# A change to a kernel

A Trainium2 kernel in raw Bass. Each change is traced through the code before it is run; then its result is given, and at the end why.

## The inputs

From the reference program:

~~~python
D_MODEL = 1024
BATCH = 1
SEQ = 256
DEPTH = 2
DEC_BATCH = 8
DEC_SEQ = 8
PAST_LEN = 2048
PAGE_SIZE = 128
N_META = 16
GDN_HEADS = 4
GDN_DK = 128
GDN_DV = 128
GDN_QK_W = GDN_HEADS * GDN_DK
GDN_V_W = GDN_HEADS * GDN_DV
GDN_CONV = 4
GDN_CONV_CH = 2 * GDN_QK_W + GDN_V_W
CHUNK = 64
SC_CH = D_MODEL - GDN_V_W
SC_CONV = 3
D_FF = 2816
NORM_EPS = 1e-6
L2_EPS = 1e-6
OFF_Q = 0
OFF_K = OFF_Q + GDN_QK_W
OFF_V = OFF_K + GDN_QK_W
OFF_Z = OFF_V + GDN_V_W
OFF_BETA = OFF_Z + GDN_V_W
OFF_A = OFF_BETA + GDN_HEADS
OFF_B = OFF_A + GDN_HEADS
OFF_C = OFF_B + SC_CH
OFF_H = OFF_C + SC_CH
PROJ_W = OFF_H + SC_CH
kernel_name = "hymba_gdn_shortconv_macaron_step"
_drawn_inputs = setup_inputs
def setup_inputs(seed: int = 0) -> dict:
    key = jax.random.key(seed)
    ks = jax.random.split(key, 20)
    nrm = jax.random.normal
    dt = jnp.exp(jax.random.uniform(ks[9], (DEPTH, GDN_HEADS), minval=math.log(1e-3), maxval=math.log(1e-1)))
    return {
        "x_prompt": nrm(ks[0], (BATCH, SEQ, D_MODEL), jnp.float32),
        "x_sample": nrm(ks[1], (DEC_BATCH, DEC_SEQ, D_MODEL), jnp.float32),
        "state_gdn": 0.1 * nrm(ks[2], (DEPTH, DEC_BATCH, GDN_HEADS, GDN_DK, GDN_DV), jnp.float32),
        "cache_gdn_conv": nrm(ks[3], (DEPTH, DEC_BATCH, GDN_CONV - 1, GDN_CONV_CH), jnp.float32),
        "cache_sconv": nrm(ks[4], (DEPTH, DEC_BATCH, SC_CONV - 1, SC_CH), jnp.float32),
        "meta_tokens": nrm(ks[5], (N_META, D_MODEL), jnp.float32),
        "w_in": nrm(ks[6], (DEPTH, D_MODEL, PROJ_W), jnp.float32) * D_MODEL ** -0.5,
        "w_out": nrm(ks[7], (DEPTH, D_MODEL, D_MODEL), jnp.float32) * D_MODEL ** -0.5,
        "conv_gdn": nrm(ks[8], (DEPTH, GDN_CONV, GDN_CONV_CH), jnp.float32) * GDN_CONV ** -0.5,
        "conv_sc": nrm(ks[10], (DEPTH, SC_CONV, SC_CH), jnp.float32) * SC_CONV ** -0.5,
        "a_log": jnp.log(jax.random.uniform(ks[11], (DEPTH, GDN_HEADS), minval=1.0, maxval=16.0)),
        "dt_bias": dt + jnp.log(-jnp.expm1(-dt)),
        "gdn_norm": 1.0 + 0.01 * nrm(ks[12], (DEPTH, GDN_DV), jnp.float32),
        "norm_gains": 1.0 + 0.01 * nrm(ks[13], (DEPTH, 6, D_MODEL), jnp.float32),
        "ffn1_gate": nrm(ks[14], (DEPTH, D_MODEL, D_FF), jnp.float32) * D_MODEL ** -0.5,
        "ffn1_up": nrm(ks[15], (DEPTH, D_MODEL, D_FF), jnp.float32) * D_MODEL ** -0.5,
        "ffn1_down": nrm(ks[16], (DEPTH, D_FF, D_MODEL), jnp.float32) * D_FF ** -0.5,
        "ffn2_gate": nrm(ks[17], (DEPTH, D_MODEL, D_FF), jnp.float32) * D_MODEL ** -0.5,
        "ffn2_up": nrm(ks[18], (DEPTH, D_MODEL, D_FF), jnp.float32) * D_MODEL ** -0.5,
        "ffn2_down": nrm(ks[19], (DEPTH, D_FF, D_MODEL), jnp.float32) * D_FF ** -0.5,
    }
def setup_inputs(seed=0):
    import zlib
    import numpy as np
    out = dict(_drawn_inputs(seed))
    spreads = {}
    factors = {}
    for name, (base, spread) in spreads.items():
        noise = np.random.default_rng([zlib.crc32(name.encode()), seed]).standard_normal(out[name].shape)
        drawn = base * np.exp(spread * noise) if base else spread * noise
        out[name] = jnp.asarray(drawn.astype(out[name].dtype))
    for name, factor in factors.items():
        out[name] = (out[name] * factor).astype(out[name].dtype)
    return out
~~~

## The kernel

This version passes the check below. Parts that the changes do not touch are left out, as marked.

~~~python
import itertools
from contextlib import ExitStack
import numpy as np
import concourse.bass as bass
from concourse import mybir
F32 = mybir.dt.float32
F32R = mybir.dt.float32r
ALU = mybir.AluOpType
ACT = mybir.ActivationFunctionType
AXIS = mybir.AxisListType
P = 128
DEPTH = 2
D_MODEL = 1024
KT = D_MODEL // P
HEADS = 4
N_PROMPT, N_META = 256, 16
SEQS, SEQ_T = 8, 8
N_SAMPLE = SEQS * SEQ_T
# ... lines 19 to 21 left out
C_TILE = 2
# ... lines 23 to 33 left out
G_LEN, S_LEN = G_SEQ0 + SEQS * G_STEP, S_SEQ0 + SEQS * S_STEP
N_UP, N_DOWN, N_IN, N_OUT = FT, 2 * KT, 14, 4
# ... lines 36 to 54 left out
SMALL_MASKS = ["pair", "ident", "lv2", "lv4", "lv8", "lv8_meta", "lv16"]
LEVELS = {0: [2, 4, 8, 16, 32, 64], 1: [2, 4, 8, 16, 32, 64], 2: [2, 4, 8]}
ORDER = [2, 0, 1]
PARTS = 3
PART_KT = [(0, 3), (3, 6), (6, KT)]
LAG = 2
PER_SLOT = 2
NO_PRODUCTS = ("unit", "nt", "o_inv", "o_low", "spread", "key_hi", "key_lo", "key_twin", "val_hi", "val_lo", "val_twin", "mirror", "place", "o_scale")
# ... lines 63 to 69 stand in the diff
for n in range(4):
    TILES += [("c", n), ("h", n)]
TILE_OF = {tile: i for i, tile in enumerate(TILES)}
HALVED = {c for c in range(CHUNKS) if not any(at <= c < at + N_DOWN for at in AT_DOWN)}
PIECE = list(itertools.accumulate([2 if c in HALVED else 1 for c in range(CHUNKS)], initial=0))
def end_of_chunk(c):
    if c < AT_IN:
# ... lines 77 to 82 left out
def delta_stages():
    after = {("kst",): [(("vt", C_TILE), LAG)]}
    for n, t in enumerate(ORDER):
# ... lines 86 to 89 left out
        for m in levels:
            after["x", t, m] = [(("nt", t), 1) if m == 2 else (("y", t, m // 2), LAG)]
            if m == SQUARE:
                after["place", t] = [(("mirror", t, m // 2), 1)]
            if m == 2 * SQUARE:
                after["x", t, m].append((("place", t), 1))
                after["yt", t, m] = [(("x", t, m), LAG)]
                continue
            after["y", t, m] = [(("x", t, m), LAG)]
# ... lines 99 to 106 left out
        read = ("ks", t) if n > 0 else ("kst",)
# ... lines 108 to 118 left out
    for half in range(2):
# ... lines 120 to 126 left out
    for k, (h, half) in enumerate(pairs):
# ... lines 128 to 137 left out
def mixer_steps():
# ... lines 139 to 141 left out
    slot_work = [[] for _ in range(end)]
# ... lines 143 to 155 left out
    for i in range(2 * HEADS):
# ... lines 157 to 159 left out
        slot_work[rows_at[i]].append(("sq_sum", i))
        if i + 2 < 2 * HEADS and rows_at[i] >= (conv_at[i + 2] + 2 if i + 2 in conv_at else 0):
            slot_work[rows_at[i]].append(("sq", i + 2))
            sq_at[i + 2] = rows_at[i]
    for i, at in conv_at.items():
        slot_work[at] += [("tap", tile[i]), ("conv", tile[i])]
        slot_work[at + 1].append(("silu", tile[i]))
        if i < 2 * HEADS and sq_at[i] > rows_at[i - 2]:
            slot_work[sq_at[i]].append(("sq", i))
    scores_at = rows_at[2 * HEADS - 1] + 1
    slot_work[scores_at].append(("norms",))
    for n, t in enumerate(ORDER):
        slot_work[scores_at + 2 * n].append(("qk", t))
        slot_work[scores_at + 2 * n + 1].append(("kk", t))
    for i in range(QKV_T + 4, tiles - 1):
        if (i - QKV_T - 8) % 2:
            slot_work[(i + 1 - first) * PARTS] += [("tap", i), ("conv", i)]
    for n in range(4):
        at = (TILE_OF["z", n] + 1 - first) * PARTS
        slot_work[max(at, gates_at + 4)].append(("silu", TILE_OF["z", n]))
    silu_end = conv_at[QKV_T - 1] + 1
    slot_work[silu_end + 1].append(("key_norms",))
    for i in range(first, tiles - 1):
        if i % 2:
            at = (i + 1 - first) * PARTS
            slot_work[at].insert(0, ("hi", i // 2, 0))
# ... lines 186 to 193 stand in the diff
    after = delta_stages()
    followers = {name: [] for name in after}
    for name, before in after.items():
        for other, lag in before:
# ... lines 198 to 204 stand in the diff
        return max([path(other) + max(lag, 1) for other, lag in followers[name]], default=0)
    left = sorted(after, key=lambda name: -path(name))
    at = {}
    def fill(now):
        chosen, products = [], 0
        for name in list(left):
            if products + (name[0] not in NO_PRODUCTS) <= PER_SLOT and now >= earliest.get(name, 0) and \
                    all(other in at and at[other] + lag <= now for other, lag in after[name]):
                chosen.append([name])
# ... lines 214 to 218 left out
    for now in range(end):
        i, p = first + now // PARTS, now % PARTS
        steps.append(("part", i, p))
        if p == PARTS - 1:
            steps.append(("evac", i))
        fillers = fill(now)
        ahead = [work for work in fillers[:1] if work[0][0] not in BEHIND]
        steps += sum(ahead, []) + slot_work[now] + sum(fillers[len(ahead):], [])
    now, tail = end, [("finish",)]
    while left:
        assert now < end + 20
        steps += sum(fill(now), [])
        if tail:
            steps.append(tail.pop())
        now += 1
    steps += tail + [("out_o", 0), ("out_o", 1), ("out_o", 2), ("out", 0), ("out", 1), ("out_o", 3)]
    return steps + [("out", m) for m in range(2, KT)]
# ... lines 236 to 242 stand in the diff
    for step in mixer_steps():
        if step[0] in EVACUATED_BY and step != ("o", C_TILE):
            order.append(step)
            engine = EVACUATED_BY[step[0]]
            left_psum[step] = (engine, n[engine])
            n[engine] += 1
    return order, left_psum, n
class Signal:
    def __init__(self, sem, per_layer=0, by=1):
        self.sem, self.per, self.by = sem, per_layer, by
    def at(self, n, layer=0):
        return (layer * self.per + n + 1) * self.by
class Chain:
    def __init__(self, engine, sem):
        self.engine, self.sem, self.n = engine, sem, 0
    def step(self, ins):
        ins.then_inc(self.sem, 1)
        self.n += 1
        self.engine.wait_ge(self.sem, self.n)
def decoder_trunk(nc, io):
    ctx = ExitStack()
    with ctx:
# ... lines 265 to 273 left out
        def sb(name, shape, dt=F32):
            return place(name, shape, dt, region(size(shape)))
        def stack(at, *specs):
            out = []
            for name, shape, dt in specs:
                out.append(place(name, shape, dt, at))
                at += (size(shape) + 31) // 32 * 32
            return out, at
        X = sb("X", [P, KT, T])
        XH = sb("XH", [P, KT, TP], F32R)
        XL = sb("XL", [P, KT, TP], F32R)
# ... lines 285 to 287 left out
        WH = [sb(f"WH{i}", [P, A_LEN], F32R) for i in range(SLOTS)]
        W8R = sb("W8R", [P, KT * 8])
        W8X = sb("W8X", [P, KT, 4 * HEADS], F32R)
        SEQ_S = sb("SEQ_S", [P, SEQS, HEADS, P])
        PR_S = sb("PR_S", [P, HEADS, P])
        PAR_ALL = sb("PAR_ALL", [P, DEPTH, N_PAR])
        HALF_G = sb("HALF_G", [P, DEPTH, 2, KT])
        EPSC = sb("EPSC", [P, 2])
        HIST_G = sb("HIST_G", [P, DEPTH, QKV_T, SEQS, G_HIST])
        HIST_S = sb("HIST_S", [P, DEPTH, 4, SEQS, S_HIST])
# ... lines 298 to 303 stand in the diff
        sq_at = region(3 * TP * 4)
        (SQX0, SQX1, ACCY), sq_end = stack(sq_at, ("SQX0", [P, TP], F32), ("SQX1", [P, TP], F32), ("ACCY", [P, TP], F32))
        (XM0, XM1), xm_end = stack(sq_at, ("XM0", [P, HEADS, P], F32), ("XM1", [P, HEADS, P], F32))
        SQX = [SQX0, SQX1]
        assert xm_end <= sq_end - (TP - T) * 4
        SQY = [sb(f"SQY{i}", [P, TP]) for i in range(2)]
        ACCX = sb("ACCX", [P, TP])
        TMP = [sb(f"TMP{i}", [P, T]) for i in range(2)]
        RC = sb("RC", [P, 4, TT])
        NEW_G = sb("NEW_G", [P, QKV_T, 1 + SEQS, G_HIST])
        NEW_S = sb("NEW_S", [P, 4, 1 + SEQS, S_HIST])
        TOK = sb("TOK", [P, 16, TT, HEADS])
        B8 = sb("B8", [P, TT, 2 * HEADS])
        NEG_A = sb("NEG_A", [P, DEPTH, HEADS])
        SEQ_EL = sb("SEQ_EL", [P, HEADS, SEQS + 1])
        SEQ_GB = sb("SEQ_GB", [P, HEADS, SEQS + 1])
        SSQ = sb("SSQ", [P, TT, 2 * HEADS])
# ... lines 321 to 324 left out
        (EXT,), at = stack(e_end - size([P, 2 * HEADS, G_LEN]), ("EXT", [P, QKV_T, G_LEN], F32))
        (OH, _, OL), _ = stack(at, ("OH", [P, HEADS, TP], F32R), ("OV", [P, HEADS, TP], F32),
                                  ("OL", [P, HEADS, TP], F32R))
        (QKV, UEXT, ZS, BY, QKM), at = stack(
            at, ("QKV", [P, QKV_T, TP], F32), ("UEXT", [P, 4, S_LEN], F32), ("ZS", [P, HEADS, T], F32),
            ("BY", [P, 4, T], F32), ("QKM", [P, TT, HEADS, P], F32))
# ... lines 331 to 348 left out
        (VS, CV0, CV1, RB2), at = stack(g_at, ("VS", [P, TT, HEADS, P], F32), ("CV0", [P, G_LEN], F32),
                                   ("CV1", [P, G_LEN], F32), ("RB2", [P, T], F32))
# ... lines 351 to 356 left out
        (DA, EGB, KST), at = stack(y_at, ("DA", [P, TT, HEADS, P], F32), ("EGB", [P, HEADS, P], F32),
                                   ("KST", [P, HEADS, P], F32))
# ... lines 359 to 365 left out
        NVP = DA
        PS = ctx.enter_context(nc.psum_tensor("PS", [P, 8, 512], F32))
        GROUP_ORDER, LEFT_PSUM, N_EVAC = delta_groups()
        GROUP_INDEX = {name: n for n, name in enumerate(GROUP_ORDER)}
        def sig(name, per, by=1):
            return Signal(ctx.enter_context(nc.semaphore(name)), per, by)
        def sem(name):
            return ctx.enter_context(nc.semaphore(name))
# ... lines 374 to 377 left out
        y_done = sig("y_done", KT // 2)
        raw_in = [[sig(f"raw_in{i}_{half}", 0, 16) for half in range(2)] for i in range(SLOTS)]
        w8_in, states_in = sig("w8_in", 1, 16), sig("states_in", 1, 16)
        w8_hi, w8_lo = sig("w8_hi", 1), sig("w8_lo", 1)
        split_hi, split_lo = sig("split_hi", PIECE[-1]), sig("split_lo", PIECE[-1])
        products, first_cols = sig("products", PRODUCTS), sig("first_cols", 2)
        x_hi, x_lo, x_sq, x_new = (sig(n, 3 * KT) for n in ("x_hi", "x_lo", "x_sq", "x_new"))
        y_copied, y_sq, y_scaled = (sig(n, 3 * KT) for n in ("y_copied", "y_sq", "y_scaled"))
        x_acc, y_acc = sig("x_acc", 3), sig("y_acc", 3 * (KT - 1))
        x_cols, x_root, x_inv, x_rows, x_rb = (sig(n, 3) for n in ("x_cols", "x_root", "x_inv", "x_rows", "x_rb"))
        y_cols, y_root, y_inv, y_rows = (sig(n, 3) for n in ("y_cols", "y_root", "y_inv", "y_rows"))
        gate_scaled, up_scaled, silu_done, h_full, h_hi, h_lo = (
            sig(n, 2 * FT) for n in ("gate_scaled", "up_scaled", "silu_done", "h_full", "h_hi", "h_lo"))
        hist_set = sig("hist_set", 1)
        proj_read = sig("proj_read", 2 * N_IN)
        tap0, conv_done = sig("tap0", QKV_T + 4), sig("conv_done", QKV_T)
        act_out = sig("act_out", QKV_T + 4)
        qk_sq, sq_summed = sig("qk_sq", 2 * HEADS), sig("sq_summed", 2 * HEADS)
# ... lines 396 to 402 stand in the diff
        to_act, to_dve = sig("to_act", 3 + TT), sig("to_dve", 1 + TT)
        gate_g = sig("gate_g", 1)
        dd_raw, dd_exp = sig("dd_raw", TT), sig("dd_exp", TT)
        pair_set, turned = sig("pair_set", TT), sig("turned", TT)
        mirrored = sig("mirrored", sum(m < SQUARE for levels in LEVELS.values() for m in levels))
        inverse_blank, placed = sig("inverse_blank", 1), sig("placed", C_TILE)
        filled = sig("filled", len(GROUP_ORDER))
        evac = {"dve": sig("evac_dve", N_EVAC["dve"]), "act": sig("evac_act", N_EVAC["act"])}
        kst_zero = sig("kst_zero", 1)
        seq_spread = sig("seq_spread", 2 * HEADS)
        key_hi, key_lo, key_twin = sig("key_hi", 2), sig("key_lo", 2), sig("key_twin", 2)
        val_hi, val_lo, val_twin = sig("val_hi", 2), sig("val_lo", 2), sig("val_twin", 2)
        o_inv, o_full, o_scaled = sig("o_inv", TT), sig("o_full", 1), sig("o_scaled", C_TILE)
        states_out, hist_out = sig("states_out", 2, 16), sig("hist_out", 2, 16)
        out_sem = sem("out_sem")
        chain_dve, chain_act = sem("chain_dve"), sem("chain_act")
        def mask(name, width=P):
            return MK[:, MASKS.index(name), 0:width]
# ... lines 421 to 428 left out
        def bank(i):
            return PS[:, i, :]
        def heads_bank(name):
            return PS[:, 5 + GROUP_INDEX[name] % 3, :].rearrange("p (h n) -> p h n", h=HEADS)
# ... lines 433 to 445 left out
        P16 = PS[:, 4, 0:48].rearrange("p (t c) -> p t c", t=TT)
        CUM = PS[:, 5 + GROUP_INDEX["cum",] % 3, :]
# ... lines 448 to 450 left out
        QK_COLS = PS[:, 4, 48:72].rearrange("p (t c) -> p t c", t=TT)
        O_COLS = PS[:, 4, 72:72 + HEADS]
        Y_COLS, X_COLS = PS[:, 7, 400:400 + TT], PS[:, 6, 400:400 + TT]
        Y_ROWS, X_ROWS = PS[:, 7, 0:TP], PS[:, 6, 0:TP]
        (BETA, G, GC, EG, NEG_EG, KTS, EL, NK, CK, WQ, RO, T0, T1, T2, T3, T4) = (TOK[:, i, :, :] for i in range(16))
        def qT(cols):
            return QKV[:, 0:HEADS, cols]
        def kT(cols):
            return QKV[:, HEADS:2 * HEADS, cols]
        def vT(cols):
            return QKV[:, 2 * HEADS:3 * HEADS, cols]
        def tcols(t):
            return slice(t * P, (t + 1) * P)
# ... lines 464 to 467 left out
            return PAR_ALL[:, layer, at:at + 1]
        def proj_bank(i):
            return i if i < 4 else 7 if i == 4 else (i - 5) % 3
        def up_bank(c, half):
            return 2 * (c % 3) + half
        def down_bank(m):
            return 2 + m % 4
# ... lines 475 to 481 stand in the diff
        def quad(n):
            return slice(n * QUAD, (n + 1) * QUAD)
        KEY_HI, KEY_LO = [(0, 1), (0, 1)], [(2, 3), (2, 3)]
        VAL_HI, VAL_LO = [(0, 2), (1, 3)], [(1, 3), (0, 2)]
        SILUS = [TILES[step[1]] for step in STEPS if step[0] == "silu"]
        program = ctx.enter_context(nc.Block())
        def slot_of(layer, c):
# ... lines 489 to 495 left out
        def piece(c, half):
            return slice(half * A_LEN // 2, (half + 1) * A_LEN // 2) if c in HALVED else slice(0, chunk_length(c))
# ... lines 498 to 502 left out
        def tokens(f):
            return T if f < 2 * DEPTH - 1 else N_PROMPT + N_SAMPLE
        def mixed(layer):
            return T if layer < DEPTH - 1 else N_PROMPT + N_SAMPLE
        def tile_tokens(layer, i):
            return mixed(layer) if TILES[i][0] in ("z", "b") else T
        def silu_of(kind, n, layer):
            return act_out.at(SILUS.index((kind, n)), layer)
# ... lines 511 to 515 left out
        def _(sp):
# ... lines 517 to 524 left out
            def load_half(layer, c, half):
                slot, cols = slot_of(layer, c), piece(c, half)
                sp.dma_start(RAW[slot][:, cols], source(layer, c)[:, cols]).then_inc(raw_in[slot][half].sem, 16)
            def load(layer, c):
                if (layer, c) >= (0, SLOTS):
                    old = ahead(layer, c, -SLOTS) if c >= SLOTS else (layer - 1, c - SLOTS + CHUNKS)
                    if old[1] in LAST_BUT_ONE:
                        sp.wait_ge(first_cols.sem, first_cols.at(LAST_BUT_ONE.index(old[1]), old[0]))
# ... lines 533 to 552 left out
            for layer in range(DEPTH):
                for c in range(CHUNKS):
# ... lines 555 to 567 left out
                    if c == 8:
                        if layer > 0:
                            sp.wait_ge(states_out.sem, states_out.at(1, layer - 1))
                        sp.dma_start(SEQ_S[:, :, :, :], io["states"][layer]).then_inc(states_in.sem, 16)
                    if (layer, c) >= (0, SLOTS):
                        load(layer, c)
            for g in range(KT // 2):
                sp.wait_ge(y_done.sem, y_done.at(g))
                own = slice(2 * g, 2 * g + 2)
                sp.dma_start(io["y"][:, own, :], X[:, own, 0:N_PROMPT + N_SAMPLE]).then_inc(out_sem, 16)
            sp.wait_ge(out_sem, 16 * KT // 2)
        @program.gpsimd
        def _(pool):
# ... lines 581 to 586 left out
            for layer in range(DEPTH):
# ... lines 588 to 597 left out
                pool.memset(KST[:, :, :], 0.0).then_inc(kst_zero.sem, 1)
                if layer > 0:
                    pool.wait_ge(hist_out.sem, hist_out.at(1, layer - 1))
                for step in STEPS:
                    what, t = step[0], step[-1]
                    if what == "evac" and TILES[t][0] == "qkv":
                        n = TILES[t][1]
                        pool.wait_ge(proj_read.sem, proj_read.at(t, layer))
# ... lines 606 to 619 left out
                    elif what == "evac" and TILES[t][0] == "h":
                        n = TILES[t][1]
                        pool.wait_ge(proj_read.sem, proj_read.at(t, layer))
# ... lines 623 to 631 left out
                pool.dma_start(io["state_s"][layer], SEQ_S[:, :, :, :]).then_inc(states_out.sem, 16)
# ... lines 633 to 635 left out
        def _(act):
            ch = Chain(act, chain_act)
            def split_high(layer, c, half):
                if layer == DEPTH:
                    return
                slot, cols = slot_of(layer, c), piece(c, half)
                act.wait_ge(*landed(layer, c, half))
                act.activation(WH[slot][:, cols], RAW[slot][:, cols], ACT.Copy).then_inc(split_hi.sem, 1)
# ... lines 644 to 647 left out
            def x_high(layer, j, m):
# ... lines 649 to 655 left out
                act.activation(XH[:, m, 0:T], X[:, m, :], ACT.Copy, scale=gain(layer, j, 0, m)).then_inc(x_hi.sem, 1)
            def x_square(layer, j, m):
                act.activation(SQ8[:, m, :], X[:, m, :], ACT.Square).then_inc(x_sq.sem, 1)
# ... lines 659 to 678 left out
            def out_tile(layer, j, m, b, n, done, ps, acc_value):
# ... lines 680 to 682 left out
                act.activation(SQY[b][:, 0:n], ps[:, 0:n], ACT.Square).then_inc(y_sq.sem, 1)
                scale = gain(layer, j, 1, m) if (layer, j) == (DEPTH - 1, 2) else 1.0
                act.activation(hidden(Y, m, n), ps[:, 0:n], ACT.Copy, scale=scale).then_inc(y_copied.sem, 1)
# ... lines 686 to 693 left out
            def ffn(layer, s):
                j, n = 2 * s, tokens(2 * layer + s)
                act.preload_act_table(ACT.Silu)
                def up_tile(c, k):
# ... lines 698 to 700 left out
                    act.activation(hidden(HH, c, n), HF[k][:, 0:n], ACT.Copy).then_inc(h_hi.sem, 1)
# ... lines 702 to 716 left out
            def tap0_of(layer, i):
# ... lines 718 to 720 left out
                act.wait_ge(proj_read.sem, proj_read.at(i, layer))
# ... lines 722 to 734 left out
            def silu(layer, i):
                kind, n = TILES[i]
                if kind == "z":
                    act.wait_ge(proj_read.sem, proj_read.at(i, layer))
                    act.activation(ZS[:, n, 0:mixed(layer)], ZS[:, n, 0:mixed(layer)], ACT.Silu).then_inc(act_out.sem, 1)
                elif kind == "qkv":
# ... lines 741 to 744 left out
                    act.activation(seqs(QKV[:, n, N_PROMPT:N_PROMPT + N_SAMPLE]),
                                   seqs(cv[:, G_SEQ0:])[:, :, 0:SEQ_T], ACT.Silu).then_inc(act_out.sem, 1)
            def evacuated(ins):
                ins.then_inc(evac["act"].sem, 1)
            def group(name, layer):
                act.wait_ge(filled.sem, filled.at(GROUP_INDEX[name], layer))
                return heads_bank(name)
# ... lines 752 to 756 left out
            def mixer(layer):
                act.preload_act_table(ACT.Exp)
                for step in STEPS:
# ... lines 760 to 766 left out
                    elif what == "sq":
# ... lines 768 to 770 left out
                        act.activation(SQX[t % 2][:, :], QKV[:, t, :], ACT.Square).then_inc(qk_sq.sem, 1)
# ... lines 772 to 782 left out
                    elif what == "cum":
                        act.wait_ge(filled.sem, filled.at(GROUP_INDEX[step], layer))
# ... lines 785 to 799 left out
                    elif what == "kt":
                        act.wait_ge(evac["act"].sem, evac["act"].at(LEFT_PSUM["cum",][1], layer))
                        if t != C_TILE:
                            act.wait_ge(filled.sem, filled.at(GROUP_INDEX["x", t, LEVELS[t][-1]], layer))
                        scaled_copy(KTL[:, t, :, :], step, layer, KTS[:, t, :])
                    elif what == "place":
                        act.wait_ge(inverse_blank.sem, inverse_blank.at(0, layer))
                        act.wait_ge(mirrored.sem, mirrored.at(NTH["mirror", t, SQUARE // 2], layer))
                        for b in range(2):
                            act.activation(N64[t][block(b), :, block(b)], NB[t][block(b), :, :], ACT.Copy)
                        for b in (3, 2, 1, 0):
                            ins = act.activation(MI[block(b), t, :, block(b)], MB[t][block(b), :, :], ACT.Copy)
                        ins.then_inc(placed.sem, 1)
                    elif what == "key_hi":
                        if t == 0:
                            act.wait_ge(filled.sem, filled.at(GROUP_INDEX["y", C_TILE, LEVELS[C_TILE][-1]], layer))
                        else:
                            act.wait_ge(filled.sem, filled.at(GROUP_INDEX["kst",], layer))
                        act.wait_ge(evac["act"].sem, evac["act"].at(LEFT_PSUM["kt", C_TILE][1], layer))
                        for q in sorted(KEY_HI[t], key=lambda q: q != t):
                            ins = act.activation(KSP[t][quad(q), :, :], KTL[quad(t), C_TILE, :, :], ACT.Copy)
                        ins.then_inc(key_hi.sem, 1)
                    elif what == "key_twin":
                        act.wait_ge(key_lo.sem, key_lo.at(NTH["key_lo", t], layer))
                        one, two = KEY_LO[t]
                        act.activation(KSP[t][quad(two), :, :], KSP[t][quad(one), :, :].bitcast(F32),
                                       ACT.Copy).then_inc(key_twin.sem, 1)
                    elif what == "val_hi":
                        act.wait_ge(evac["dve"].sem, evac["dve"].at(LEFT_PSUM["nv", C_TILE][1], layer))
                        for q in VAL_HI[t]:
                            ins = act.activation(VSP[t][quad(q), :, :], NVP[quad(t), C_TILE, :, :], ACT.Copy)
                        ins.then_inc(val_hi.sem, 1)
                    elif what == "val_twin":
                        act.wait_ge(val_lo.sem, val_lo.at(NTH["val_lo", t], layer))
# ... lines 834 to 847 stand in the diff
                    elif what == "o_cols":
                        act.wait_ge(to_act.sem, to_act.at(3 + NTH[step], layer))
                        act.activation(T1[:, t, :], T0[:, t, :], ACT.Sqrt).then_inc(to_dve.sem, 1)
                    elif what == "o_scale":
                        act.wait_ge(o_inv.sem, o_inv.at(NTH["o_inv", t], layer))
                        own = kT(tcols(t))
                        for h in range(HEADS):
                            ins = act.activation(own[:, h, :], own[:, h, :], ACT.Copy, scale=RO[:, t, h:h + 1])
                        ins.then_inc(o_scaled.sem, 1)
                    elif what == "rob":
# ... lines 858 to 861 left out
                        cols = slice(t * P, min((t + 1) * P, mixed(layer)))
                        act.activation(OH[:, :, cols], kT(cols), ACT.Copy).then_inc(o_hi.sem, 1)
                    elif what == "finish":
# ... lines 865 to 868 left out
                        act.activation(XH[:, HEADS:KT - 1, 0:n], BY[:, 0:3, 0:n], ACT.Copy).then_inc(mix_hi.sem, 1)
                        act.wait_ge(mix_y.sem, mix_y.at(3, layer))
                        act.activation(XH[:, KT - 1, 0:n], BY[:, 3, 0:n], ACT.Copy).then_inc(mix_hi.sem, 1)
                    elif what == "out":
# ... lines 873 to 875 left out
                        out_tile(layer, 1, m, m % 2, mixed(layer), products.at(PR_OUT + m, layer), PS[:, OUT_BANK[m % 4], :],
# ... lines 877 to 898 left out
            for layer in range(DEPTH):
# ... lines 900 to 903 left out
                act.activation(W8X[:, :, 0:2 * HEADS], W8R[:, :].rearrange("p (k c) -> p k c", k=KT),
                               ACT.Copy).then_inc(w8_hi.sem, 1)
# ... lines 906 to 912 left out
        def _(dve):
            ch = Chain(dve, chain_dve)
            def split_low(layer, c, half):
                if layer == DEPTH:
                    return
                slot, cols = slot_of(layer, c), piece(c, half)
# ... lines 919 to 929 left out
            def x_sum(layer, j):
# ... lines 931 to 933 left out
                dve.tensor_tensor(ACCX[:, 0:T], SQ8[:, 0, :], SQ8[:, 1, :], ALU.add).then_inc(x_acc.sem, 1)
# ... lines 935 to 951 left out
            def boundary(layer, j):
# ... lines 953 to 964 left out
                def add(m):
                    dve.wait_ge(y_scaled.sem, y_scaled.at(j * KT + m, layer))
                    dve.tensor_tensor(X[:, m, 0:n], X[:, m, 0:n], TMP[m % 2][:, 0:n], ALU.add).then_inc(x_new.sem, 1)
                if nxt[0] == DEPTH:
                    for g in range(KT // 2):
                        own = slice(2 * g, 2 * g + 2)
# ... lines 971 to 973 left out
                        dve.tensor_tensor(X[:, own, 0:n], X[:, own, 0:n], Y[:, own, 0:n], ALU.add).then_inc(y_done.sem, 1)
# ... lines 975 to 1000 left out
            def ffn(layer, s):
                j, n = 2 * s, tokens(2 * layer + s)
                def up_tile(c, k):
                    dve.wait_ge(products.sem, products.at(PR_UP[s] + c, layer))
                    dve.tensor_tensor(GR[k][:, 0:n], PS[:, up_bank(c, 0), 0:n], RB[:, 0:n], ALU.mult).then_inc(gate_scaled.sem, 1)
                    dve.tensor_tensor(UR[k][:, 0:n], PS[:, up_bank(c, 1), 0:n], RB[:, 0:n], ALU.mult).then_inc(up_scaled.sem, 1)
# ... lines 1007 to 1055 left out
            def projected(layer, i):
                kind, n = TILES[i]
                ps, own = PS[:, proj_bank(i), :], tile_tokens(layer, i)
# ... lines 1059 to 1068 left out
                else:
                    dve.wait_ge(proj_read.sem, proj_read.at(i - 1, layer))
                    ins = spread(UEXT[:, n, :], S_HIST, S_SEQ0, S_STEP, ps, TMP[n % 2])
                ins.then_inc(proj_read.sem, 1)
            def group(name, layer):
                dve.wait_ge(filled.sem, filled.at(GROUP_INDEX[name], layer))
                return heads_bank(name)
            def evacuated(ins):
                ins.then_inc(evac["dve"].sem, 1)
            def own(name, layer):
                dve.wait_ge(evac["dve"].sem, evac["dve"].at(LEFT_PSUM[name][1], layer))
            def act_group(name, layer):
                dve.wait_ge(evac["act"].sem, evac["act"].at(LEFT_PSUM[name][1], layer))
            def mixer(layer):
                for step in STEPS:
# ... lines 1084 to 1090 left out
                    elif what == "gate_read":
                        dve.wait_ge(filled.sem, filled.at(GROUP_INDEX["gate_rows",], layer))
# ... lines 1093 to 1114 left out
                    elif what == "cum":
                        dve.wait_ge(filled.sem, filled.at(GROUP_INDEX[step], layer))
# ... lines 1117 to 1134 left out
                    elif what == "qk":
                        group(step, layer)
                        act_group(("gb", t), layer)
                        dve.tensor_tensor(qT(tcols(t)), qT(tcols(t)), QKM[:, t, :, :], ALU.mult).then_inc(q_decayed.sem, 1)
                        dve.wait_ge(q_decayed.sem, q_decayed.at(NTH[step], layer))
# ... lines 1140 to 1203 left out
                    elif what == "st":
# ... lines 1205 to 1209 left out
                        else:
                            for h in range(HEADS):
                                ins = dve.scalar_tensor_tensor(PR_S[:, h, :], PR_S[:, h, :], EL[:, t, h:h + 1], st[:, h, :],
                                                               ALU.mult, ALU.add)
                        evacuated(ins)
# ... lines 1215 to 1218 left out
                    elif what == "val_lo":
                        dve.wait_ge(val_hi.sem, val_hi.at(NTH["val_hi", t], layer))
                        dve.tensor_tensor(VSP[t][quad(VAL_LO[t][0]), :, :], NVP[quad(t), C_TILE, :, :],
                                          VSP[t][quad(t), :, :].bitcast(F32), ALU.subtract).then_inc(val_lo.sem, 1)
                    elif what == "spread":
# ... lines 1224 to 1228 left out
                        if NTH[step] == 0:
                            dve.wait_ge(seq_out.sem, seq_out.at(0, layer))
                        if NTH[step] >= 2:
                            dve.wait_ge(filled.sem, filled.at(GROUP_INDEX[SEQ_NAMES[NTH[step] - 2]], layer))
                        dve.tensor_tensor(buf[:, :, :], per_seq, which, ALU.mult).then_inc(seq_spread.sem, 1)
                    elif what == "sn":
                        _, h, half = step
                        sn = group(step, layer)
                        for q in range(4):
                            s = 4 * half + q
# ... lines 1239 to 1244 stand in the diff
                            sums = O_COLS
                        else:
                            act_group(("o", t), layer)
                            sums = T2[:, t, :]
                            ch.step(dve.reduce_sum(sums, vT(tcols(t)), AXIS.X))
                        dve.scalar_tensor_tensor(T0[:, t, :], sums, 1.0 / P, WQ[:, t, :],
                                                 ALU.mult, ALU.add).then_inc(to_act.sem, 1)
# ... lines 1252 to 1254 left out
                    elif what == "rob":
                        cols = slice(t * P, min((t + 1) * P, mixed(layer)))
                        n = cols.stop - cols.start
                        rob = group(step, layer)
                        if t != C_TILE:
                            dve.wait_ge(act_out.sem, silu_of("z", HEADS - 1, layer))
                            evacuated(dve.scalar_tensor_tensor(kT(cols), rob, PAR_ALL[:, layer, C_GN:C_GN + 1], ZS[:, :, cols],
                                                               ALU.mult, ALU.mult))
                            continue
                        dve.wait_ge(seq_copied.sem, seq_copied.at(0, layer))
                        ins = dve.scalar_tensor_tensor(kT(cols), kT(cols), PAR_ALL[:, layer, C_GN:C_GN + 1], rob[:, :, 0:n],
                                                       ALU.mult, ALU.mult)
                        evacuated(ins)
                        own(step, layer)
                        dve.wait_ge(act_out.sem, silu_of("z", HEADS - 1, layer))
                        dve.tensor_tensor(kT(cols), kT(cols), ZS[:, :, cols], ALU.mult).then_inc(o_full.sem, 1)
                    elif what == "o_low":
                        cols = slice(t * P, min((t + 1) * P, mixed(layer)))
# ... lines 1273 to 1325 left out
        def _(pe):
# ... lines 1327 to 1337 left out
            def rows(col, out):
# ... lines 1339 to 1346 left out
            def x_rows_out(layer, j):
                pe.wait_ge(x_inv.sem, x_inv.at(j, layer))
                rows(RC[:, 3, :], X_ROWS).then_inc(x_rows.sem, 1)
# ... lines 1350 to 1437 left out
            def out_norm(layer, j):
# ... lines 1439 to 1450 left out
                rows(RC[:, 1, :], Y_ROWS).then_inc(y_rows.sem, 1)
                if not last:
                    keep_busy(7)
            def evacuated(name, layer):
                engine, count = LEFT_PSUM[name]
                pe.wait_ge(evac[engine].sem, evac[engine].at(count, layer))
            def bank_free(name, layer):
                index = GROUP_INDEX[name]
                if index >= 3:
                    evacuated(GROUP_ORDER[index - 3], layer)
                if index == 2:
                    pe.wait_ge(proj_read.sem, proj_read.at(4, layer))
            def per_head_products(name, layer, lhsT, rhs, transpose=False):
                bank_free(name, layer)
                out = heads_bank(name)
                for h in range(HEADS):
                    if transpose:
                        ins = pe.transpose(out[:, h, :], lhsT(h), mask("ident"))
                    else:
                        ins = pe.matmul(out[:, h, :], lhsT(h), rhs(h), start=True, stop=True)
                ins.then_inc(filled.sem, 1)
            def seq_scores(step, layer, rhs):
# ... lines 1473 to 1477 left out
                ins.then_inc(filled.sem, 1)
# ... lines 1479 to 1483 left out
            def mixer(layer):
# ... lines 1485 to 1488 left out
                for step in STEPS:
# ... lines 1490 to 1492 left out
                    elif what == "part":
# ... lines 1494 to 1496 left out
                        if part == 0:
                            if i > 4:
                                pe.wait_ge(proj_read.sem, proj_read.at(i - 5 if i < 8 else i - 3, layer))
# ... lines 1500 to 1512 left out
                    elif what == "gate_rows":
# ... lines 1514 to 1526 left out
                        ins.then_inc(filled.sem, 1)
# ... lines 1528 to 1532 left out
                    elif what == "cum":
# ... lines 1534 to 1540 left out
                        ins.then_inc(filled.sem, 1)
# ... lines 1542 to 1558 left out
                    elif what == "x":
# ... lines 1560 to 1579 left out
                        ins.then_inc(filled.sem, 1)
                    elif what == "y":
                        _, t, m = step
                        evacuated(("x", t, m), layer)
                        if m > 2:
                            mirror_made(t, m // 2)
                        bank_free(step, layer)
                        out = heads_bank(step)
                        for h in range(HEADS):
                            if m == SQUARE:
# ... lines 1590 to 1593 left out
                            else:
                                for b in range(P // SQUARE):
                                    ins = pe.matmul(out[block(b), h, 0:SQUARE // 2], MB[t][block(b), h, :],
                                                    XB[t][block(b), h, 0:SQUARE // 2], start=True, stop=True)
                        ins.then_inc(filled.sem, 1)
                    elif what == "yt":
                        _, t, m = step
                        evacuated(("x", t, m), layer)
                        bank_free(step, layer)
                        for h in range(HEADS):
                            ins = pe.matmul(heads_bank(step)[0:m, h, 0:m], XB[t][m:P, h, 0:m], MI[m:P, t, h, m:P],
                                            start=True, stop=True)
# ... lines 1606 to 1638 stand in the diff
                        per_head_products(step, layer, lambda h: kT(tcols(t))[:, h, :], lambda h: PR_S[:, h, :])
                    elif what == "nv":
                        evacuated(("kst",) if t == C_TILE else ("ks", t), layer)
                        if t == C_TILE:
                            mirror_made(t, LEVELS[t][-1])
                            bank_free(step, layer)
                            for h in range(HEADS):
                                for b in range(P // SQUARE):
                                    ins = pe.matmul(heads_bank(step)[block(b), h, :], MB[t][block(b), h, :], VS[block(b), t, h, :],
                                                    start=True, stop=True)
                            ins.then_inc(filled.sem, 1)
                        else:
                            evacuated(("yt", t, LEVELS[t][-1]), layer)
                            per_head_products(step, layer, lambda h: MI[:, t, h, :], lambda h: VS[:, t, h, :])
                    elif what == "st":
                        evacuated(("nv", t), layer)
                        evacuated(("kt", t), layer)
                        part = slice(META_AT, META_AT + N_META) if t == C_TILE else slice(0, P)
                        per_head_products(step, layer, lambda h: KTL[part, t, h, :], lambda h: NVP[part, t, h, :])
                    elif what == "o" and t != C_TILE:
                        evacuated(("nv", t), layer)
                        pe.wait_ge(q_decayed.sem, q_decayed.at(ORDER.index(t), layer))
                        evacuated(("qk", t), layer)
                        bank_free(step, layer)
                        out = heads_bank(step)
                        for h in range(HEADS):
                            pe.matmul(out[:, h, :], QKM[:, t, h, :], NVP[:, t, h, :], start=True, stop=False)
                            ins = pe.matmul(out[:, h, :], qT(tcols(t))[:, h, :], PR_S[:, h, :], start=False, stop=True)
                        ins.then_inc(filled.sem, 1)
                    elif what == "sn":
# ... lines 1669 to 1672 left out
                        pe.matmul(heads_bank(step), KSP[half][:, h, :], SEQ_BUF[NTH[step] % 2][:, :, :],
                                  start=True, stop=True).then_inc(filled.sem, 1)
                    elif what == "o_cols" and t == C_TILE:
                        pe.wait_ge(seq_copied.sem, seq_copied.at(0, layer))
# ... lines 1677 to 1687 left out
                    elif what == "out_o":
# ... lines 1689 to 1692 left out
                        if m < 3:
                            pe.wait_ge(proj_read.sem, proj_read.at(2 * N_IN - 3 + m, layer))
                        else:
                            pe.wait_ge(seq_copied.sem, seq_copied.at(0, layer))
# ... lines 1697 to 1722 left out
def constants():
    at = np.arange(P)
# ... lines 1725 to 1742 left out
    for n, name in enumerate(SMALL_MASKS):
# ... lines 1744 to 1746 left out
        cols = j if width == SQUARE else j // m * 2 * m + j % m
# ... lines 1748 to 1808 left out
~~~

## The check

Each version is built for the chip and then run in the instruction-level simulator with its race detector on. The run must end, and the outputs must be finite and agree with the reference within bounds. A version can fail by a data race, a semaphore race, a deadlock, NaN or inf, wrong values, a read of memory that it has not written, or a refusal by the build. The simulator fills memory that was never written with NaN and refuses most reads of bytes that still belong to an earlier tile.

## Change 1, to the kernel above

~~~diff
--- before.py
+++ after.py
@@ -63,7 +63,6 @@
 SQUARE = 32
 BEHIND = ("rob", "o_inv", "o_low", "o_scale")
 QUAD = 32
-READS = 2 * HEADS
 READ_AT, OUT_AT = 35, 49
 TILES = [("qkv", n) for n in range(6)] + [("z", 0), ("qkv", 6), ("qkv", 7), ("z", 1), ("qkv", 8), ("z", 2), ("qkv", 9), ("z", 3),
                                          ("qkv", 10), ("qkv", 11)] + [("b", n) for n in range(4)]
@@ -186,8 +185,9 @@
             slot_work[at + 1].insert(0, ("hi", i // 2, 1))
             slot_work[at + 1].append(("lo", i // 2, 0))
             slot_work[at + 2].append(("lo", i // 2, 1))
-    for n in range(READS):
-        slot_work[READ_AT + n].append(("read", n))
+    slot_work[READ_AT - 2].append(("gather",))
+    slot_work[READ_AT] += [("rd", 0), ("rd", 1), ("rdt", 0)]
+    slot_work[READ_AT + 2].append(("rdt", 1))
     slot_work[OUT_AT].append(("oC",))
     slot_work[end - 3].append(("hi", N_IN - 1, 0))
     slot_work[end - 2] += [("lo", N_IN - 1, 0), ("hi", N_IN - 1, 1)]
@@ -198,7 +198,7 @@
             followers[other].append((name, lag))
     earliest = {("vt", t): silu_end + 3 for t in ORDER}
     earliest.update({("unit", t): scores_at + 2 * n + 2 for n, t in enumerate(ORDER)})
-    earliest["kst",] = READ_AT + READS - 1 + LAG
+    earliest["kst",] = READ_AT + 5 + LAG
     earliest["o", C_TILE] = OUT_AT + 1
     latest = {("nv", C_TILE): OUT_AT - LAG}
     def path(name):
@@ -236,7 +236,7 @@
 EVACUATED_BY = {
     "gate_rows": "dve", "cum": "act", "gb": "act", "qk": "dve", "kk": "dve", "vt": "act", "x": "dve", "y": "dve",
     "yt": "dve", "kt": "act", "kst": "dve", "nv": "dve", "ks": "dve", "o": "act", "st": "dve", "rob": "dve",
-    "sn": "dve",
+    "sn": "dve", "rd": "act", "rdt": "act",
 }
 def delta_groups():
     order, left_psum, n = [], {}, {"dve": 0, "act": 0}
@@ -298,6 +298,8 @@
         GATE_P = sb("GATE_P", [P, DEPTH, 2, HEADS])
         MK = sb("MK", [P, len(MASKS), P])
         SMK = sb("SMK", [P, len(SMALL_MASKS), SQUARE])
+        RDS = sb("RDS", [P, HEADS, P])
+        QS = sb("QS", [P, HEADS, N_SAMPLE])
         IND = sb("IND", [P, SEQS + 1])
         IND4 = sb("IND4", [P, SEQS // 2])
         RB = sb("RB", [P, T])
@@ -396,7 +398,7 @@
         mix_y, mix_hi, mix_lo = sig("mix_y", 4), sig("mix_hi", 2), sig("mix_lo", 2)
         o_hi, o_lo = sig("o_hi", TT), sig("o_lo", TT)
         q_decayed = sig("q_decayed", TT)
-        seq_read, seq_keys, seq_out = sig("seq_read", 1), sig("seq_keys", 1), sig("seq_out", 1)
+        gathered, seq_out, seq_added = sig("gathered", 1), sig("seq_out", 1), sig("seq_added", 1)
         new_hist, qk_hist = sig("new_hist", 2), sig("qk_hist", 1)
         key_norm, seq_copied = sig("key_norm", 1), sig("seq_copied", 1)
         small = sig("small", 2)
@@ -475,7 +477,6 @@
         STEPS = mixer_steps()
         SEQ_G = SEQ_GB[:, :, :]
         SEQ_READ = PS[:, 3, :].rearrange("p (h n) -> p h n", h=HEADS)
-        READ_QK = PS[:, 3, :].rearrange("p (h two n) -> p h two n", h=HEADS, two=2)
         NTH = {step: sum(other[0] == step[0] for other in STEPS[:n]) for n, step in enumerate(STEPS)}
         SEQ_NAMES = [name for name in GROUP_ORDER if name[0] == "sn"]
         SEQ_BUF = [SB0, SB1]
@@ -834,14 +835,35 @@
                         one, two = VAL_LO[t]
                         act.activation(VSP[t][quad(two), :, :], VSP[t][quad(one), :, :].bitcast(F32),
                                        ACT.Copy).then_inc(val_twin.sem, 1)
-                    elif what == "read" and t == READS - 1:
-                        act.wait_ge(seq_read.sem, seq_read.at(0, layer))
-                        act.wait_ge(kst_zero.sem, kst_zero.at(0, layer))
-                        act.activation(KST[:, :, 0:N_SAMPLE], READ_QK[:, :, 1, :], ACT.Copy).then_inc(seq_keys.sem, 1)
+                    elif what == "gather":
+                        act.wait_ge(q_decayed.sem, q_decayed.at(ORDER.index(C_TILE), layer))
+                        by_seq = RDS[:, :, :].rearrange("p h (s n) -> p h s n", s=SEQS)
+                        sample = slice(N_PROMPT, N_PROMPT + N_SAMPLE)
+                        for n, rows in enumerate((qT(sample), kT(sample))):
+                            ins = act.activation(by_seq[:, :, :, n * SEQ_T:(n + 1) * SEQ_T],
+                                                 rows.rearrange("p h (s n) -> p h s n", s=SEQS), ACT.Copy)
+                        ins.then_inc(gathered.sem, 1)
+                    elif what == "rd":
+                        rows = group(step, layer)
+                        if t == 0:
+                            act.wait_ge(filled.sem, filled.at(GROUP_INDEX["rd", 1], layer))
+                        else:
+                            act.wait_ge(filled.sem, filled.at(GROUP_INDEX["rdt", 0], layer))
+                        evacuated(act.activation(RDS[:, :, :], rows, ACT.Copy))
+                    elif what == "rdt":
+                        by_seq = group(step, layer).rearrange("p h (c n) -> p h c n", n=SQUARE)
+                        own = slice(t * N_SAMPLE // 2, (t + 1) * N_SAMPLE // 2)
+                        if t == 0:
+                            act.wait_ge(kst_zero.sem, kst_zero.at(0, layer))
+                        act.activation(KST[:, :, own].rearrange("p h (c n) -> p h c n", n=SEQ_T), by_seq[:, :, :, SEQ_T:2 * SEQ_T],
+                                       ACT.Copy)
+                        evacuated(act.activation(QS[:, :, own].rearrange("p h (c n) -> p h c n", n=SEQ_T),
+                                                 by_seq[:, :, :, 0:SEQ_T], ACT.Copy))
                     elif what == "o" and t == C_TILE:
                         act.wait_ge(seq_out.sem, seq_out.at(0, layer))
-                        act.activation(kT(tcols(t)), SEQ_READ, ACT.Copy)
-                        act.activation(vT(tcols(t)), SEQ_READ, ACT.Square).then_inc(seq_copied.sem, 1)
+                        ch.step(act.activation(kT(tcols(t))[:, :, N_SAMPLE:], SEQ_READ[:, :, N_SAMPLE:], ACT.Copy))
+                        act.wait_ge(seq_added.sem, seq_added.at(0, layer))
+                        act.activation(vT(tcols(t)), kT(tcols(t)), ACT.Square).then_inc(seq_copied.sem, 1)
                     elif what == "o":
                         act.activation(kT(tcols(t)), group(step, layer), ACT.Copy)
                         evacuated(act.activation(vT(tcols(t)), heads_bank(step), ACT.Square))
@@ -1239,6 +1261,11 @@
                             ins = dve.scalar_tensor_tensor(SEQ_S[:, s, h, :], SEQ_S[:, s, h, :], SEQ_EL[:, h, s:s + 1],
                                                            sn[:, q, :], ALU.mult, ALU.add)
                         evacuated(ins)
+                    elif what == "o" and t == C_TILE:
+                        dve.wait_ge(seq_out.sem, seq_out.at(0, layer))
+                        act_group(("rdt", 1), layer)
+                        sample = kT(tcols(t))[:, :, 0:N_SAMPLE]
+                        dve.tensor_tensor(sample, SEQ_READ[:, :, 0:N_SAMPLE], QS[:, :, :], ALU.add).then_inc(seq_added.sem, 1)
                     elif what == "o_cols":
                         if t == C_TILE:
                             dve.wait_ge(small.sem, small.at(1, layer))
@@ -1606,33 +1633,30 @@
                         ins.then_inc(filled.sem, 1)
                     elif what == "kt":
                         per_head_products(step, layer, lambda h: kT(tcols(t))[:, h, :], None, transpose=True)
-                    elif what == "read":
-                        h, half = t // 2, t % 2
+                    elif what == "rd":
                         if t == 0:
                             pe.wait_ge(states_in.sem, states_in.at(0, layer))
-                            pe.wait_ge(proj_read.sem, proj_read.at(3, layer))
-                            pe.wait_ge(q_decayed.sem, q_decayed.at(ORDER.index(C_TILE), layer))
-                        for s in range(half * SEQS // 2, (half + 1) * SEQS // 2):
-                            own = slice(s * SEQ_T, (s + 1) * SEQ_T)
-                            cols = slice(N_PROMPT + s * SEQ_T, N_PROMPT + (s + 1) * SEQ_T)
-                            ins = pe.matmul(READ_QK[:, h, :, own], SEQ_S[:, s, h, :], QKV[:, h:2 * HEADS:HEADS, cols],
-                                            start=(h == 0 and s == 0), stop=(h == HEADS - 1 and s == SEQS - 1))
-                        if t == READS - 1:
-                            ins.then_inc(seq_read.sem, 1)
+                            pe.wait_ge(gathered.sem, gathered.at(0, layer))
+                        bank_free(step, layer)
+                        for h in range(HEADS):
+                            for c in range(SEQS // 2):
+                                n = t * SEQS // 2 + c
+                                ins = pe.matmul(heads_bank(step)[c * SQUARE:c * SQUARE + 2 * SEQ_T, h, :],
+                                                RDS[:, h, n * 2 * SEQ_T:(n + 1) * 2 * SEQ_T], SEQ_S[:, n, h, :], start=True, stop=True)
+                        ins.then_inc(filled.sem, 1)
+                    elif what == "rdt":
+                        evacuated(("rd", t), layer)
+                        per_head_products(step, layer, lambda h: RDS[:, h, :], None, transpose=True)
                     elif what == "oC":
                         t = C_TILE
-                        pe.wait_ge(seq_keys.sem, seq_keys.at(0, layer))
+                        pe.wait_ge(proj_read.sem, proj_read.at(3, layer))
                         evacuated(("nv", t), layer)
                         evacuated(("qk", t), layer)
                         for h in range(HEADS):
-                            pe.matmul(SEQ_READ[:, h, 0:N_SAMPLE], NVP[:, t, h, :], QKM[:, t, h, 0:N_SAMPLE],
-                                      start=False, stop=True, skip_group_check=True)
-                        for h in range(HEADS):
-                            ins = pe.matmul(SEQ_READ[:, h, N_SAMPLE:], NVP[:, t, h, :], QKM[:, t, h, N_SAMPLE:],
-                                            start=True, stop=True)
+                            ins = pe.matmul(SEQ_READ[:, h, :], NVP[:, t, h, :], QKM[:, t, h, :], start=True, stop=True)
                         ins.then_inc(seq_out.sem, 1)
                     elif what == "kst":
-                        pe.wait_ge(seq_keys.sem, seq_keys.at(0, layer))
+                        evacuated(("rdt", 1), layer)
                         per_head_products(step, layer, lambda h: KST[:, h, :], None, transpose=True)
                     elif what == "ks":
                         evacuated(("st", ORDER[ORDER.index(t) - 1]), layer)
~~~

### Trace

1. Hunks in order.
- H1: drops `READS`.
- H2: schedule gets `gather` in slot 33, `rd` 0, `rd` 1, `rdt` 0 in slot 35, `rdt` 1 in slot 37.
- H3: `earliest["kst",]` goes from 35+8-1+2 = 44 to 35+5+2 = 42.
- H4: `rd`, `rdt` become groups evacuated by act; banks 5..7 rotation, `filled`, `evac["act"]` counts change.
- H5: new SBUF `RDS` [128,4,128] (2048 B per partition), `QS` [128,4,64] (1024 B).
- H6: semaphores `seq_read`, `seq_keys` replaced by `gathered`, `seq_added`.
- H7: drops `READ_QK` (bank 3).
- H8: act `gather`, `rd`, `rdt`; `o` for C_TILE now reads part of `SEQ_READ`, waits `seq_added`.
- H9: dve adds `SEQ_READ[:, :, 0:64]` and `QS` into `kT`.
- H10: pe `rd`, `rdt`; `oC` one matmul per head; `kst` waits on `("rdt", 1)`.

2. Group indices. The three groups of slot 35 are appended together, and fillers go before or after the whole `slot_work[now]` list, so they are consecutive: `rd0` = g, `rd1` = g+1, `rdt0` = g+2, three different banks. Does `bank_free` close a cycle? It waits on g-3, g-2, g-1, all earlier steps. Counters come from `delta_groups`, which includes the new names, and each new act step calls `evacuated` once and each pe step increments `filled` once. Counts agree.

3. Deadlock test in slot 35. PE order: rd0, rd1, rdt0. Act rd0 waits `filled` at rd1; PE rd1 needs only `bank_free`. PE rdt0 waits `evacuated(("rd", 0))`, which then comes. Act rd1 waits `filled` at rdt0, met. Act rdt0 follows. PE rdt1 waits act rd1. No cycle. `gather` in slot 33 waits `q_decayed` of C_TILE, `ORDER.index(2)` = 0; act also feeds dve `qk` through `act_group(("gb", t))`, so `qk` 2 has to stand before slot 33. `scores_at` is taken from `rows_at`, which is computed in lines left out.

4. `RDS` life on SBUF. `gather` writes [128,4,8,0:8] (q) and [128,4,8,8:16] (k): all 128 columns of each head. `gathered` fires on the second copy only; ScalarE is strict FIFO per the Trainium skill, PSUM page. PE rd0 reads columns n*16:(n+1)*16 for n = 0..3, rd1 for n = 4..7. Act rd0 overwrites `RDS` after `filled` at rd1, so both reads are over. PE rdt0 reads after the evac; act rd1 overwrites after `filled` at rdt0; rdt1 reads after act rd1. The next layer's `gather` follows act `rdt` 1 of this layer, which waited on `filled` at rdt1. SBUF order holds.

5. The `rd` matmuls, by hand. Output `heads_bank(step)[c*32 : c*32+16, h, :]`, c = 0..3: partitions 0-15, 32-47, 64-79, 96-111, columns h*128..h*128+127. lhsT is [128,16], rhs `SEQ_S[:, n, h, :]` [128,128], output [16,128]. Start partitions 0/32/64/96 are the column positions that the Trainium skill, "TensorE: Matmul & The Clock Gate", allows. Each has `start=True, stop=True`, nothing accumulates, so the cleared written-bits do no harm. Partitions 16-31, 48-63, 80-95, 112-127 of the bank are not written by `rd`.

6. The evacuation. `act.activation(RDS[:, :, :], rows, ACT.Copy)` reads `rows = group(step, layer)`, the whole [128,4,128] bank, the 64 unwritten partitions included. Who wrote these bytes? `PS` is one tensor, so no other tile owns them. Banks 5..7 rotate among groups from `gate_rows` on; `gb`, `qk`, `kk`, `vt` use `heads_bank`, and `vt` and `kt` style groups through `per_head_products` write `out[:, h, :]` on all partitions when lhsT is 128 wide. Banks 5 also serve `up_bank` (0..5) and `down_bank` (2..5) in the first ffn, columns 0:n only, n = T. By slot 35 the three `qk` and three `kk` groups precede (step 3 needs `qk` 2 before 33; six groups in consecutive slots). Their writing lines (`seq_scores`, 1473-1477, 1542-1558) are left out. Stale finite data is what the printed code suggests, not never-written bytes.

7. Does the stale data spread? `rdt` is `pe.transpose(out[:, h, :], RDS[:, h, :], ident)`: partition p becomes column p. Each output column belongs to one source partition. Act `rdt` views columns as (c n), n = 32, and takes 8:16 to `KST`, 0:8 to `QS`; columns 16..31 of each block, the stale ones, are never read by act. The bank is later overwritten with `start=True`. Stale values stay out of the outputs.

8. Values. rd row c*32+j: j<8 is q token j times `SEQ_S[n,h]`, j in 8..15 is k. After the transpose [dv, token], as `READ_QK[:, h, two, own]` held. t = 0: `own` = 0:32, sequences 0..3; t = 1: 32:64, sequences 4..7, n = 4+c. Layout matches. Shapes [128,4,4,8] on both sides.

9. Removed waits. `proj_read.at(3)` guarded bank 3; it moves to `oC`, now first writer of bank 3. `q_decayed` passes through `gathered`. `seq_keys` guarded act's read of bank 3, which is gone; `kst` waits `evac["act"]` at rdt1, incremented by the `QS` copy issued after the `KST` copy on the FIFO queue. `kst_zero` is waited at t = 0. `kst` at 42 or later follows slot 37.

10. Bank 3 after `oC`. `oC` ends with `seq_out`. Act: `wait_ge(seq_out)`, then at once reads `SEQ_READ[:, :, 64:]`. Dve: `wait_ge(seq_out)`, `act_group(("rdt", 1))`, then reads `SEQ_READ[:, :, 0:64]`. Is anything between these two reads? The rdt1 evac is act's work from slot 37, before act's step `o`; it says nothing about the later copy. `ch.step` increments `chain_act`, on which only act waits. Act waits `seq_added` after its copy, not before. Both reads are released by the same increment and cover bank 3 on all four quadrants. The Trainium skill, "PSUM — Partial Sum Buffer", states that a ScalarE read with a VectorE read on one bank × quadrant collides even on disjoint columns, raises `PSUM_COLLISION` and gives wrong data. In the passing version act alone read bank 3. The step is reached on dve: `delta_groups` skips `("o", C_TILE)` only for counters, and `STEPS` holds it. Unordered pair on bank 3 in every layer.

11. Remainder. Dve operands: one PSUM input, one SBUF input, legal. The Square reads `kT` after `ch.step` and `seq_added`; `seq_copied` thus implies both reads of bank 3 are done before `out_o` 3. `QS` rewritten next layer after `seq_added` on act. Dve's write of `kT` sample columns follows `oC`, which on PE follows `kt` and `nv`. SBUF grows by 3072 B; the total cannot be formed from the printed lines.

12. Weighing. Build: no illegal operand found, space not decidable. Step 6 reads unwritten-by-`rd` partitions, likely stale and finite, a possible fault only, resting on unseen lines. Step 10 is certain from printed lines: two engines on bank 3 with no ordering, in layer 0 after `oC`. The forecast is a data race in the form of a PSUM bank conflict.

Verdict before the run: it fails with a data race (chance of passing: 22 in 100).

### Result

The version failed with a data race.

~~~text
PsumBankConflict: PSUM bank conflict (core 0): DVE READ(PS) and the earlier Activation READ(PS) both use PSUM bank 3, partitions 0-31, and nothing orders them: the earlier instruction is Activation instruction #308 and engine DVE is only synchronized with Activation instructions through #307.
Prior Instruction I-1445 : ACT Activation wait:S[seq_out]>=1 out=[dt.float32@QKV_106_set+1856:[[4608, 128], [384, 4], [1, 64]]] in=[dt.float32@PS_set+1600:[[4096, 128], [128, 4], [1, 64]], 0, 1, 0] func=ActivationFunctionType.Copy  update:S[chain_act]++1
Current Instruction I-3636 : DVE TensorTensor wait:S[evac_act]>=8 out=[dt.float32@QKV_106_set+1792:[[4608, 128], [384, 4], [1, 64]]] in=[dt.float32@PS_set+1536:[[4096, 128], [128, 4], [1, 64]], dt.float32@QS_74_set:[[256, 128], [1, 256]]] op=AluOpType.add  update:S[seq_added]++1
~~~

## Trying a fix

Step 10 found it: Activation #308 (I-1445, `update:S[chain_act]++1`) is the copy of `SEQ_READ[:, :, N_SAMPLE:]`, and I-3636 is the DVE add. Its `S[evac_act]>=8` does not cover #308, and DVE is synchronized with Activation only through #307. One repair is to order the two reads; the existing `seq_added` can do it.

~~~diff
--- before.py
+++ after.py
@@ -862,6 +862,6 @@
                     elif what == "o" and t == C_TILE:
                         act.wait_ge(seq_out.sem, seq_out.at(0, layer))
+                        act.wait_ge(seq_added.sem, seq_added.at(0, layer))
                         ch.step(act.activation(kT(tcols(t))[:, :, N_SAMPLE:], SEQ_READ[:, :, N_SAMPLE:], ACT.Copy))
-                        act.wait_ge(seq_added.sem, seq_added.at(0, layer))
                         act.activation(vT(tcols(t)), kT(tcols(t)), ACT.Square).then_inc(seq_copied.sem, 1)
                     elif what == "o":
~~~

The ScalarE copy now starts only after the DVE add has completed, so bank 3 has one reader at a time. The add waits for `seq_out` and the earlier `rdt` 1 evacuation, neither of which needs the copy, so no cycle forms. The counts stay the same, and `seq_copied` still follows both reads. The remaining risk is a later fault in layer 1 or in the values, hidden because the run stopped in layer 0; it seems small. Chance of passing: 83 in 100.

The patched version passed the check.

The run confirms that the swap removes the reported conflict, with no later fault in either layer and outputs that agree with the reference; the patched version was not run on a chip. It cures the fault: DVE's add ends before ScalarE's copy starts. It gives up only the overlap of those two reads. `act.wait_ge(seq_out.sem, ...)` stays but is implied by `seq_added`. No other printed place shows the slip.

## Why change 1 failed

The rule is in the Trainium skill, "PSUM — Partial Sum Buffer": two engines may not use one bank × quadrant at once, reads against reads and disjoint columns included. Before the change, ScalarE was the one reader of `SEQ_READ`, so `seq_out` was enough.

A chip would be harmed where the reads overlap: that page gives status 1004 and wrong data. Overlap is likely, since both reads follow `seq_out`; not run.

The trace in hindsight. Step 10 decided it, with the right pair and bank. One sentence there is too wide: "act alone read bank 3". Dve reads that bank in `projected` (`proj_bank(3)` = 3) and in `ffn` (`up_bank(1, 1)` = 3); the claim holds for `SEQ_READ` and `READ_QK`. Step 9's "now first writer of bank 3" holds only after projection tile 3, which `proj_read.at(3, layer)` guards.

Steps 3 and 6 rested on left-out lines (the `rows_at` behind `scores_at`, the earlier groups' writers), and step 11's order of `kt` before `oC` is not printed. Step 3's demand that `qk` 2 stand before slot 33 is too strict: the printed waits ask that act's `gb` 2 come before `gather`, and that `qk` 2 come before `rd` 0 on PE, which stands in slot 35. Step 6's inference that all six `qk` and `kk` groups precede slot 35 does not follow: `qk` 2 is the first of them, at `scores_at`, and the last stands at `scores_at` + 5, so `qk` 2 before slot 33 still allows slot 37. The patched version keeps the whole-bank `rd` copy, the schedule, `RDS` and `QS`, so the doubts on unwritten partitions, deadlock and space are settled for the build and simulator only.

To carry over. When a change splits the evacuation of one PSUM bank × quadrant between ScalarE and VectorE, check that one read waits on the other's completion, or keep both on one engine. A shared wait on the producer and disjoint columns do not separate them.
